# A change to a kernel

A Trainium2 kernel in Tile for eight cores. Each change is traced through the code before it is run; then its result is given, and at the end why.

## The inputs

From the reference program:

~~~python
D_MODEL = 1024
BATCH = 1
SEQ = 2048
DEPTH = 1
DEC_BATCH = 1
DEC_SEQ = 1024
PAST_LEN = 128
CONV_WIDTH = 512
CONV_KERNEL = 31
N_HEADS = 4
HEAD_DIM = 64
V_DIM = 2 * HEAD_DIM
ATTN_WIDTH = N_HEADS * V_DIM
QK_WIDTH = N_HEADS * 2 * HEAD_DIM
ROPE_THETA = 10000.0
Q_BLOCK = 128
ALPHA = (2.0 * DEPTH) ** 0.25
BETA = (8.0 * DEPTH) ** -0.25
LN_EPS = 1e-5
SPLIT_SIZES = (CONV_WIDTH, CONV_WIDTH, CONV_WIDTH,
               QK_WIDTH, QK_WIDTH, ATTN_WIDTH,
               ATTN_WIDTH,
               D_MODEL, D_MODEL)
IN_WIDTH = sum(SPLIT_SIZES)
SPLIT_POINTS = tuple(int(v) for v in np.cumsum(SPLIT_SIZES)[:-1])
kernel_name = "hybrid_conformer_diffattn_encoder"
_first_inputs = setup_float32
_narrow_inputs = setup_float32
~~~

The reference program's inputs, by name, type and shape, before any split over the cores:

~~~text
x_prompt: bfloat16 [1, 2048, 1024]
x_sample: bfloat16 [1, 1024, 1024]
w_in: bfloat16 [1, 1024, 5632]
b_in: bfloat16 [1, 5632]
conv_dw: bfloat16 [1, 31, 512]
conv_dw_b: bfloat16 [1, 512]
conv_ln_g: bfloat16 [1, 512]
conv_ln_b: bfloat16 [1, 512]
w_conv_proj: bfloat16 [1, 512, 1024]
b_conv_proj: bfloat16 [1, 1024]
lam_q1: bfloat16 [1, 64]
lam_k1: bfloat16 [1, 64]
lam_q2: bfloat16 [1, 64]
lam_k2: bfloat16 [1, 64]
subln_g: bfloat16 [1, 128]
w_attn_o: bfloat16 [1, 512, 1024]
w_out: bfloat16 [1, 1024, 1024]
b_out: bfloat16 [1, 1024]
ln_g: bfloat16 [1, 1024]
ln_b: bfloat16 [1, 1024]
~~~

## The kernel

This version passes the check below.

~~~python
import ml_dtypes
import numpy as np
import concourse.bass as bass
from concourse import mybir
from concourse.libnrt import PhysicalAddress, get_dma_mask_from_physical
from concourse.libnrt_rust import logical_to_physical_core_id
BF = mybir.dt.bfloat16
F32 = mybir.dt.float32
I32 = mybir.dt.int32
AF = mybir.ActivationFunctionType
ALU = mybir.AluOpType
X = mybir.AxisListType.X
NC = 8
SEQ, DSEQ, D = 2048, 1024, 1024
SP, SS = SEQ // NC, DSEQ // NC
T = SP + SS
HALO = 15
TH = T + 4 * HALO
TAPS = 31
CW = SP + 2 * HALO + SS + 2 * HALO
CN = CW - 2 * HALO
ALPHA = 2.0 ** 0.25
LAM_INIT = 0.2
EPS = 1e-5
OSC = 2.0 ** -20
OCLAMP = 3.0e19 * OSC
SSQ_MAX = 3.4028234663852886e38 * OSC * OSC
GROUPS = [list(range(8))]
C_GA, C_GB, C_CG, C_Q, C_K, C_V, C_AG, C_MC, C_MA = 0, 512, 1024, 1536, 2048, 2560, 3072, 3584, 4608
B_DWB, B_LNG, B_LNB, B_CP, B_SUB = 44, 48, 52, 56, 64
KS = 4 * SS
V1 = 4 * 129
VP = 2 * V1 + 4
ARMS = 512
NPE = 24
SAFE = 64.0 * 60.0 * 60.0
def input_shard_spec():
    return {}
def _tables():
    bf = ml_dtypes.bfloat16
    inv = 1.0 / np.power(10000.0, np.arange(0, 64, 2, dtype=np.float32) / 64.0)
    inv128 = np.tile(inv, 4)
    tab = np.zeros((NC, 128, 2 * T + 64), dtype=np.float32)
    for r in range(NC):
        pos = np.concatenate([r * SP + np.arange(SP), r * SS + np.arange(SS)]).astype(np.float32)
        ang = inv128[:, None] * pos[None, :]
        tab[r, :, 0:T] = np.cos(ang)
        tab[r, :, T:2 * T] = np.sin(ang)
        tab[r, :, 2 * T:2 * T + 60] = 1.0
        if r == 0:
            tab[r, :, 2 * T:2 * T + 15] = 0.0
            tab[r, :, 2 * T + 30:2 * T + 45] = 0.0
        if r == NC - 1:
            tab[r, :, 2 * T + 15:2 * T + 30] = 0.0
            tab[r, :, 2 * T + 45:2 * T + 60] = 0.0
    cst = np.zeros((128, 4, 128), dtype=np.float32)
    cst[:, 0, :] = np.eye(128)
    for p in range(128):
        c, d = divmod(p, 64)
        if d < 32:
            cst[c * 64 + d + 32, 1, p] = -1.0
        else:
            cst[c * 64 + d - 32, 1, p] = 1.0
    cst[0:64, 2, 0:64] = 1.0
    cst[64:128, 2, 64:128] = 1.0
    cst[:, 3, :] = 1.0 / 512.0
    return tab.astype(bf), cst.astype(bf)
def kernel(tc, ins, outs):
    nc = tc.nc
    tab_np, cst_np = _tables()
    tab_d = nc.inline_tensor(tab_np, name="pos_tables")
    cst_d = nc.inline_tensor(cst_np, name="const_mats")
    pid = nc.sync.partition_id()
    w_in = ins["w_in"][0]
    import contextlib
    with contextlib.ExitStack() as st:
        st.enter_context(tc.manual_schedule())
        def sbp(name, bufs=1):
            return st.enter_context(tc.sbuf_pool(name=name, bufs=bufs))
        cp = sbp("cp")
        wp = sbp("wp", 4)
        ep = sbp("ep", 4)
        tp = sbp("tp", 2)
        sp_ = sbp("small", 4)
        pg = st.enter_context(tc.psum_pool(name="pg", bufs=2))
        pss = st.enter_context(tc.psum_pool(name="pss", bufs=2))
        pso = st.enter_context(tc.psum_pool(name="pso", bufs=2))
        mode = [0, "gosgos"]
        def gt(dt=F32, n=512):
            k = mode[1][mode[0] % len(mode[1])]
            mode[0] += 1
            if k == "o":
                return pso.tile([128, n], dt, name="o")
            if k == "s":
                w = pss.tile([128, 2 * n], dt, name="s")
                return w[:, 0:n]
            return pg.tile([128, n], dt, name="g")
        xp, xs = ins["x_prompt"][0], ins["x_sample"][0]
        cst = cp.tile([128, 4, 128], BF, name="cst")
        nc.scalar.dma_start(out=cst[:], in_=cst_d[:])
        ident, perm, bones, omean = cst[:, 0, :], cst[:, 1, :], cst[:, 2, :], cst[:, 3, :]
        def wload(c0, q=None, parts=1):
            t = wp.tile([128, 8, 512], BF, name="w")
            src = w_in[:, c0:c0 + 512].rearrange("(a p) f -> p a f", p=128)
            n = 512 // parts
            for i in range(parts):
                (q or nc.sync).dma_start(out=t[:, :, i * n:(i + 1) * n], in_=src[:, :, i * n:(i + 1) * n])
            return t
        w_gb = wp.tile([128, 8, 512], BF, name="w")
        gsrc = w_in[:, C_GB:C_GB + 512].rearrange("(a p) f -> p a f", p=128)
        xn = cp.tile([128, 3, D], BF, name="xn")
        xh = ep.tile([128, D], BF, name="e")
        nc.scalar.dma_start(out=w_gb[:, 0:4, :], in_=gsrc[:, 0:4, :])
        nc.sync.dma_start(out=xn[:, 0, :], in_=xp[bass.ds(pid * SP, 128), :])
        nc.sync.dma_start(out=xn[:, 1, :], in_=xp[bass.ds(pid * SP + 128, 128), :])
        nc.sync.dma_start(out=xn[:, 2, :], in_=xs[bass.ds(pid * SS, 128), :])
        apid = nc.scalar.partition_id()
        nc.scalar.dma_start(out=xh[0:15, :], in_=xp[bass.ds((apid * SP + SEQ - HALO) % SEQ, HALO), :])
        nc.scalar.dma_start(out=xh[15:30, :], in_=xp[bass.ds((apid * SP + SP) % SEQ, HALO), :])
        nc.scalar.dma_start(out=xh[30:45, :], in_=xs[bass.ds((apid * SS + DSEQ - HALO) % DSEQ, HALO), :])
        nc.scalar.dma_start(out=xh[45:60, :], in_=xs[bass.ds((apid * SS + SS) % DSEQ, HALO), :])
        nc.sync.dma_start(out=w_gb[:, 4:8, :], in_=gsrc[:, 4:8, :])
        brow = cp.tile([128, 128], BF, name="brow")
        nc.vector.memset(brow[:], 0.0)
        def rowload(r0, ap, n):
            nc.gpsimd.dma_start(out=brow[r0:r0 + n, :], in_=ap.rearrange("(n p) -> n p", p=128))
        rowload(0, ins["b_in"][0], 44)
        rowload(B_DWB, ins["conv_dw_b"][0], 4)
        rowload(B_LNG, ins["conv_ln_g"][0], 4)
        rowload(B_LNB, ins["conv_ln_b"][0], 4)
        rowload(B_CP, ins["b_conv_proj"][0], 8)
        rowload(B_SUB, ins["subln_g"][0], 1)
        cdw = cp.tile([TAPS, 512], BF, name="cdw")
        nc.gpsimd.dma_start(out=cdw[:], in_=ins["conv_dw"][0])
        w_ga = wload(C_GA)
        tab = cp.tile([128, 2 * T + 64], BF, name="tab")
        nc.sync.dma_start(out=tab[:], in_=tab_d[bass.ds(pid, 1), :, :].rearrange("o p f -> p (o f)"))
        cosT, sinT, msk = tab[:, 0:T], tab[:, T:2 * T], tab[:, 2 * T:2 * T + 60]
        w_k = wload(C_K)
        w_v = wload(C_V)
        bcst = cp.tile([128, 512 + 3 * D], BF, name="bcst")
        nc.sync.dma_start(out=bcst[:, 0:512], in_=ins["b_in"][0, C_V:C_V + 512].partition_broadcast(128))
        lamv = cp.tile([128, 4, 64], BF, name="lamv")
        for i, n in enumerate(("lam_q1", "lam_k1", "lam_q2", "lam_k2")):
            nc.sync.dma_start(out=lamv[:, i, :], in_=ins[n][0].partition_broadcast(128))
        xT = cp.tile([128, 8, TH], BF, name="xT")
        for i in range(4):
            n = 128 if i < 3 else 60
            ps = gt(BF, 1024)
            for k in range(8):
                src = xn[:, i, k * 128:(k + 1) * 128] if i < 3 else xh[0:60, k * 128:(k + 1) * 128]
                nc.tensor.transpose(ps[:, k * 128:k * 128 + n], src, ident if i < 3 else cst[0:60, 0, 0:60])
            o, s = xT[:, :, i * 128:i * 128 + n], ps[:].rearrange("p (k t) -> p k t", k=8)[:, :, 0:n]
            nc.vector.tensor_copy(o[:, 0:4], s[:, 0:4])
            nc.scalar.copy(o[:, 4:8], s[:, 4:8])
        bT = cp.tile([128, 128], F32, name="bT")
        ps = gt(BF, 1024)
        nc.tensor.transpose(ps[:, 0:128], brow[:], ident)
        nc.vector.tensor_copy(bT[:], ps[:, 0:128])
        bTh = cp.tile([128, 128], F32, name="bTh")
        nc.vector.tensor_scalar(bTh[:], in0=bT[:], scalar1=0.5, scalar2=None, op0=ALU.mult)
        cw = cp.tile([128, 4, 32], F32, name="cw")
        ps = gt(BF, 1024)
        for a in range(4):
            nc.tensor.transpose(ps[:, a * 32:a * 32 + TAPS], cdw[:, a * 128:(a + 1) * 128], cst[0:TAPS, 0, 0:TAPS])
        nc.vector.tensor_copy(cw[:, :, 0:TAPS], ps[:, 0:128].rearrange("p (a t) -> p a t", a=4)[:, :, 0:TAPS])
        agsc = cp.tile([128, 1], F32, name="agsc")
        nc.vector.tensor_scalar(agsc[:], in0=bT[:, B_SUB:B_SUB + 1], scalar1=0.5 * (1.0 - LAM_INIT), scalar2=None, op0=ALU.mult)
        agb = cp.tile([128, 4], F32, name="agb")
        nc.vector.tensor_scalar(agb[:], in0=bT[:, C_AG // 128:C_AG // 128 + 4], scalar1=agsc[:], scalar2=None, op0=ALU.mult)
        cgb = cp.tile([128, 4], F32, name="cgb")
        nc.vector.tensor_scalar(cgb[:], in0=bT[:, C_CG // 128:C_CG // 128 + 4], scalar1=0.25, scalar2=None, op0=ALU.mult)
        mhalf = cp.tile([128, 1], F32, name="mhalf")
        nc.gpsimd.memset(mhalf[:], -0.5)
        def lam_setup():
            lp = sp_.tile([128, 2, 64], F32, name="lp", bufs=1)
            nc.vector.tensor_tensor(lp[:, 0, :], lamv[:, 0, :], lamv[:, 1, :], op=ALU.mult)
            nc.vector.tensor_tensor(lp[:, 1, :], lamv[:, 2, :], lamv[:, 3, :], op=ALU.mult)
            ls = sp_.tile([128, 2], F32, name="ls")
            nc.vector.tensor_reduce(ls[:], in_=lp[:], axis=X, op=ALU.add)
            le = sp_.tile([128, 2], F32, name="le")
            nc.scalar.activation(out=le[:], in_=ls[:], func=AF.Exp)
            nlam = cp.tile([128, 2], F32, name="nlam")
            nc.vector.memset(nlam[:, 0:1], OSC)
            nc.vector.tensor_scalar(nlam[:, 1:2], in0=le[:, 1:2], scalar1=le[:, 0:1], scalar2=-LAM_INIT, op0=ALU.subtract, op1=ALU.add)
            nc.vector.tensor_scalar(nlam[:, 1:2], in0=nlam[:, 1:2], scalar1=OSC, scalar2=None, op0=ALU.mult)
            return nlam
        def proj(wt, j, n):
            ps = gt()
            for k in range(8):
                nc.tensor.matmul(ps[:, 0:n], lhsT=wt[:, k, j * 128:(j + 1) * 128], rhs=xT[:, k, 0:n], start=k == 0, stop=k == 7)
            return ps
        def bcol(c0, j):
            return c0 // 128 + j
        u = cp.tile([128, 4, CW], BF, name="u")
        uh = cp.tile([128, 4, 60], BF, name="uh")
        def glu(a):
            ps = proj(w_gb, a, TH)
            tb = tp.tile([128, 512], F32, name="tb")
            i = bcol(C_GB, a)
            nc.scalar.activation(out=tb[:, 0:TH], in_=ps[:, 0:TH], func=AF.Tanh, scale=0.5, bias=bTh[:, i:i + 1])
            ps = proj(w_ga, a, TH)
            av = tp.tile([128, 512], F32, name="av")
            i = bcol(C_GA, a)
            nc.scalar.activation(out=av[:, 0:TH], in_=ps[:, 0:TH], func=AF.Identity, scale=0.5, bias=bTh[:, i:i + 1])
            nc.vector.scalar_tensor_tensor(u[:, a, 15:15 + SP], in0=tb[:, 0:SP], scalar=1.0, in1=av[:, 0:SP], op0=ALU.add, op1=ALU.mult)
            nc.vector.scalar_tensor_tensor(u[:, a, 301:301 + SS], in0=tb[:, SP:T], scalar=1.0, in1=av[:, SP:T], op0=ALU.add, op1=ALU.mult)
            nc.vector.scalar_tensor_tensor(uh[:, a, :], in0=tb[:, T:TH], scalar=1.0, in1=av[:, T:TH], op0=ALU.add, op1=ALU.mult)
            for j, o in enumerate((0, 15 + SP, 30 + SP, 45 + SP + SS)):
                nc.gpsimd.tensor_tensor(u[:, a, o:o + 15], uh[:, a, j * 15:j * 15 + 15], msk[:, j * 15:j * 15 + 15], op=ALU.mult)
        accs = [tp.tile([128, CN], F32, name=f"acc{a}", bufs=1) for a in range(4)]
        def taps(eng, a, n=TAPS):
            acc = accs[a]
            for j in range(n):
                if j == 0:
                    eng.tensor_scalar(acc[:], in0=u[:, a, 0:CN], scalar1=cw[:, a, 0:1], scalar2=bT[:, B_DWB + a:B_DWB + a + 1], op0=ALU.mult, op1=ALU.add)
                else:
                    eng.scalar_tensor_tensor(acc[:], in0=u[:, a, j:j + CN], scalar=cw[:, a, j:j + 1], in1=acc[:], op0=ALU.mult, op1=ALU.add)
                yield
        vq = []
        def run(q, n):
            while n and q:
                g = q.pop(0)
                try:
                    next(g)
                    q.append(g)
                    n -= 1
                except StopIteration:
                    pass
        def vec(n):
            run(vq, n)
        payk = cp.tile([128, 4 * SP], BF, name="payk")
        payv = cp.tile([128, VP], BF, name="payv")
        pays = cp.tile([128, KS + V1], BF, name="pays")
        qT = cp.tile([128, 4, T], BF, name="qT")
        qst = cp.tile([128, 4], F32, name="qst")
        kP = cp.tile([128, NC, 4 * SP], BF, name="kP")
        vP = cp.tile([128, NC, VP], BF, name="vP")
        kvS = cp.tile([128, NC, KS + V1], BF, name="kvS")
        pv3 = payv[:, 0:2 * V1].rearrange("p (t h e) -> p t h e", t=2, h=4)
        ps3 = pays[:, KS:KS + V1].rearrange("p (h e) -> p h e", h=4)
        nc.gpsimd.memset(pv3[:, :, :, 128:129], 1.0)
        nc.gpsimd.memset(ps3[:, :, 128:129], 1.0)
        def rope(wt, c0, h, dst, stat, eng):
            ps = proj(wt, h, T)
            kb = tp.tile([128, CN], BF, name="kb")
            i = bcol(c0, h)
            nc.scalar.activation(out=kb[:, 0:T], in_=ps[:, 0:T], func=AF.Identity, bias=bT[:, i:i + 1])
            t1 = tp.tile([128, CN], BF, name="t1")
            eng.tensor_tensor(t1[:, 0:T], kb[:, 0:T], cosT, op=ALU.mult)
            yield
            ps2 = gt()
            nc.tensor.matmul(ps2[:, 0:T], lhsT=perm, rhs=kb[:, 0:T], start=True, stop=True)
            t2 = tp.tile([128, CN], BF, name="t2")
            nc.vector.tensor_tensor(t2[:, 0:T], ps2[:, 0:T], sinT, op=ALU.mult)
            for o, c, n in dst:
                nc.vector.tensor_tensor(o, t1[:, c:c + n], t2[:, c:c + n], op=ALU.add)
            yield
            sq = tp.tile([128, CN], BF, name="sq")
            for o, c, n in dst:
                nc.scalar.activation(out=sq[:, c:c + n], in_=o, func=AF.Square)
            yield
            ps4 = gt()
            nc.tensor.matmul(ps4[:, 0:T], lhsT=bones, rhs=sq[:, 0:T], start=True, stop=True)
            nc.vector.tensor_reduce(stat, in_=ps4[:, 0:T], axis=X, op=ALU.max)
            yield
        def vproj(t):
            ps = gt()
            for k in range(8):
                nc.tensor.matmul(ps[:], lhsT=xT[:, k, t * 128:(t + 1) * 128], rhs=w_v[:, k, :], start=k == 0, stop=k == 7)
            dst = pv3[:, t, :, 0:128] if t < 2 else ps3[:, :, 0:128]
            nc.vector.tensor_tensor(dst, ps[:].rearrange("p (h e) -> p h e", h=4), bcst[:, 0:512].rearrange("p (h e) -> p h e", h=4), op=ALU.add)
        kst = cp.tile([128, 4], F32, name="kst")
        b_out, ln_g, ln_b = (bcst[:, 512 + i * D:512 + (i + 1) * D] for i in range(3))
        nc.gpsimd.dma_start(out=b_out, in_=ins["b_out"][0].partition_broadcast(128))
        for a in range(4):
            glu(a)
            if a == 0:
                nc.vector.tensor_scalar(b_out, in0=b_out, scalar1=1.0 / ALPHA, scalar2=None, op0=ALU.mult)
                for t in range(3):
                    nc.gpsimd.tensor_tensor(xn[:, t, :], xn[:, t, :], b_out, op=ALU.add)
            else:
                vq.append(taps(nc.vector, a, TAPS - NPE if a == 1 else TAPS))
                vec(4 if a < 3 else 2)
        w_q = wload(C_Q)
        w_cg = wload(C_CG)
        kr = []
        for h in range(4):
            kr.append(rope(w_k, C_K, h, [(payk[:, h * SP:(h + 1) * SP], 0, SP), (pays[:, h * SS:(h + 1) * SS], SP, SS)], kst[:, h:h + 1], nc.gpsimd))
            next(kr[h])
            if h >= 1:
                next(kr[h - 1])
            vec(1)
        w_ag = wload(C_AG)
        with tc.collective(replica_groups=GROUPS, shared_outs=[kP[:], vP[:], kvS[:]], sems=3) as cc:
            incs = []
            def bcast(n, o, i):
                incs.append(cc.remote_dma_broadcast_einops(o[:], i[:], remote_sem=cc.sems[n], repeat="R p f -> S p R f"))
            vproj(0)
            next(kr[3])
            vec(2)
            next(kr[0])
            next(kr[1])
            bcast(0, kP, payk)
            vproj(1)
            vec(2)
            next(kr[0])
            next(kr[1])
            next(kr[2])
            next(kr[3])
            vproj(2)
            next(kr[2])
            next(kr[3])
            nc.vector.tensor_scalar(payv[:, 2 * V1:VP], in0=kst[:], scalar1=1.02, scalar2=None, op0=ALU.mult)
            vec(2)
            bcast(1, vP, payv)
            bcast(2, kvS, pays)
            for n, o in enumerate((kP, vP, kvS)):
                cc.wait_inc(cc.sems[n], incs[n], acquire=[o[:]])
        for i, n in ((1, "ln_g"), (2, "ln_b")):
            nc.gpsimd.dma_start(out=bcst[:, 512 + i * D:512 + (i + 1) * D], in_=ins[n][0].partition_broadcast(128))
        dgs = {}
        def conv_diag(a, j0):
            n = TAPS - j0
            cwb = sp_.tile([128, TAPS, 1], BF, name="cwb", bufs=2)
            nc.vector.tensor_copy(cwb[:, j0:TAPS, 0], cw[:, a, j0:TAPS])
            dg = wp.tile([128, 4096], BF, name="w") if a == 0 else cp.tile([128, n * 128], BF, name="dg1")
            dgs[a] = dg[:, 0:n * 128].rearrange("p (j q) -> p j q", j=n)
            nc.gpsimd.tensor_tensor(dgs[a], ident.unsqueeze(1).to_broadcast([128, n, 128]), cwb[:, j0:TAPS, :].to_broadcast([128, n, 128]), op=ALU.mult)
        def conv_pe(a, j0):
            ps = gt()
            for j in range(j0, TAPS):
                nc.tensor.matmul(ps[:, 0:CN], lhsT=dgs[a][:, j - j0, :], rhs=u[:, a, j:j + CN], start=j == j0, stop=j == TAPS - 1)
            if j0 == 0:
                nc.scalar.activation(out=accs[a][:], in_=ps[:, 0:CN], func=AF.Identity, bias=bT[:, B_DWB + a:B_DWB + a + 1])
            else:
                nc.vector.tensor_tensor(accs[a][:], ps[:, 0:CN], accs[a][:], op=ALU.add)
        qr = []
        for h in range(4):
            qr.append(rope(w_q, C_Q, h, [(qT[:, h, :], 0, T)], qst[:, h:h + 1], nc.gpsimd))
            next(qr[h])
            if h >= 1:
                next(qr[h - 1])
            vec(1)
        nlam = lam_setup()
        cg = cp.tile([128, 4, T], BF, name="cg")
        ag = cp.tile([128, 4, T], BF, name="ag")
        def gate(wt, c0, j, dst, hscale, hbias):
            ps = proj(wt, j, T)
            t = tp.tile([128, 512], F32, name="tb")
            i = bcol(c0, j)
            nc.scalar.activation(out=t[:, 0:T], in_=ps[:, 0:T], func=AF.Tanh, scale=0.5, bias=bTh[:, i:i + 1])
            hh = tp.tile([128, 512], F32, name="av")
            nc.scalar.activation(out=hh[:, 0:T], in_=ps[:, 0:T], func=AF.Identity, scale=hscale, bias=hbias)
            nc.vector.scalar_tensor_tensor(dst, in0=t[:, 0:T], scalar=1.0, in1=hh[:, 0:T], op0=ALU.add, op1=ALU.mult)
        sig = cp.tile([128, 16, T], BF, name="sig")
        oc = cp.tile([128, 3, 2, 128], F32, name="oc")
        ss = cp.tile([128, 3, 4], F32, name="ss")
        slow = cp.tile([128, 3, 4, 128], BF, name="slow")
        nc.gpsimd.memset(slow[:], 0.0)
        flagf = cp.tile([128, 1], F32, name="flagf")
        flk = []
        flagt = cp.tile([1, 1], I32, name="flagt")
        oT = cp.tile([128, 4, T], BF, name="oT")
        ones = cp.tile([1, 128], BF, name="ones")
        nc.gpsimd.memset(ones[:], 1.0)
        kP4 = kP[:].rearrange("p r (h t) -> p r h t", h=4)
        kS4 = kvS[:, :, 0:KS].rearrange("p r (h t) -> p r h t", h=4)
        vP5 = vP[:, :, 0:2 * V1].rearrange("p r (t h e) -> p r t h e", t=2, h=4)
        vS5 = kvS[:, :, KS:KS + V1].rearrange("p r (t h e) -> p r t h e", t=1, h=4)
        kmb = sp_.tile([128, 1], BF, name="kmb")
        def flag1():
            km = sp_.tile([128, 4], F32, name="km")
            nc.vector.tensor_reduce(km[:], in_=vP[:, :, 2 * V1:VP].rearrange("p r h -> p h r"), axis=X, op=ALU.max)
            nc.vector.tensor_tensor(km[:], km[:], qst[:], op=ALU.mult)
            km1 = sp_.tile([128, 1], F32, name="km1")
            nc.vector.tensor_reduce(km1[:], in_=km[:], axis=X, op=ALU.max)
            nc.vector.tensor_scalar(kmb[:], in0=km1[:], scalar1=1.02, scalar2=None, op0=ALU.mult)
        def flag2():
            psf = gt(BF, 1024)
            nc.tensor.transpose(psf[0:1, 0:128], kmb[:], ident)
            kmx = sp_.tile([1, 1], BF, name="kmx")
            nc.vector.tensor_reduce(kmx[:], in_=psf[0:1, 0:128], axis=X, op=ALU.max)
            nc.vector.tensor_scalar(flagt[:], in0=kmx[:], scalar1=SAFE, scalar2=None, op0=ALU.is_lt)
            flk.append(kmx)
        def flag3():
            psb = gt()
            nc.tensor.matmul(psb[:, 0:1], lhsT=ones[:], rhs=flk[0][:], start=True, stop=True)
            nc.vector.tensor_scalar(flagf[:], in0=psb[:, 0:1], scalar1=SAFE, scalar2=None, op0=ALU.is_lt)
        def geom(prompt):
            nq = SP if prompt else SS
            k4, v5 = (kP4, vP5) if prompt else (kS4, vS5)
            return nq, 0 if prompt else SP, k4, v5, nq // 128, 512 // nq
        def normalize(oe, t, h):
            o2 = oe[:, 0:258].rearrange("p (c e) -> p c e", c=2)
            r = sp_.tile([128, 2], F32, name="r")
            nc.vector.reciprocal(r[:].rearrange("p (c o) -> p c o", o=1), o2[:, :, 128:129])
            nc.vector.tensor_tensor(r[:], r[:], nlam[:], op=ALU.mult)
            tmp = sp_.tile([128, 128], F32, name="otmp", bufs=2)
            nc.vector.tensor_scalar(tmp[:], in0=o2[:, 1, 0:128], scalar1=r[:, 1:2], scalar2=None, op0=ALU.mult)
            nc.vector.scalar_tensor_tensor(oc[:, t, h % 2, :], in0=o2[:, 0, 0:128], scalar=r[:, 0:1], in1=tmp[:], op0=ALU.mult, op1=ALU.add)
            nc.vector.tensor_scalar(oc[:, t, h % 2, :], in0=oc[:, t, h % 2, :], scalar1=OCLAMP, scalar2=-OCLAMP, op0=ALU.min, op1=ALU.max)
        def fin_sq(t0, t1, h):
            for t in range(t0, t1):
                sq = sp_.tile([128, 128], F32, name="osq", bufs=2)
                nc.scalar.activation(out=sq[:], in_=oc[:, t, h % 2, :], func=AF.Square, accum_out=ss[:, t, h:h + 1])
        fins = {}
        def fin_stat(t0, t1, h):
            n = t1 - t0
            fin = sp_.tile([128, 2], F32, name="fin")
            rr = sp_.tile([128, 2], F32, name="rr")
            nc.vector.tensor_scalar(fin[:, 0:n], in0=ss[:, t0:t1, h], scalar1=SSQ_MAX, scalar2=None, op0=ALU.is_le)
            nc.vector.tensor_scalar(rr[:, 0:n], in0=ss[:, t0:t1, h], scalar1=1.0 / 128.0, scalar2=EPS * OSC * OSC, op0=ALU.mult, op1=ALU.add)
            nc.gpsimd.tensor_tensor(rr[:, 0:n], rr[:, 0:n], mhalf[:].to_broadcast([128, n]), op=ALU.pow)
            fins[0] = (fin, rr)
        def fin_on(t0, t1, h, fast=True):
            fin, rr = fins[0]
            n = t1 - t0
            if fast:
                nc.vector.scalar_tensor_tensor(rr[:, 0:n], in0=rr[:, 0:n], scalar=flagf[:], in1=fin[:, 0:n], op0=ALU.mult, op1=ALU.mult)
                on = tp.tile([128, 2, 128], BF, name="on")
            else:
                nc.vector.tensor_tensor(rr[:, 0:n], rr[:, 0:n], fin[:, 0:n], op=ALU.mult)
                on = slow[:, t0:t1, h, :]
            for t in range(t0, t1):
                (nc.vector if fast else nc.gpsimd).tensor_scalar(on[:, t - t0, :], in0=oc[:, t, h % 2, :], scalar1=rr[:, t - t0:t - t0 + 1], scalar2=None, op0=ALU.mult)
            fins[1] = on
        def fin_tr(t0, t1, h):
            on = fins[1]
            ps = gt()
            for t in range(t0, t1):
                o = ps[:, (t - t0) * 128:(t - t0 + 1) * 128]
                nc.tensor.matmul(o, lhsT=on[:, t - t0, :], rhs=ident, start=True, stop=False)
                nc.tensor.matmul(o, lhsT=slow[:, t, h, :], rhs=ident, start=False, stop=True)
            c = slice(t0 * 128, t1 * 128)
            nc.vector.tensor_tensor(oT[:, h, c], ps[:, 0:(t1 - t0) * 128], ag[:, h, c], op=ALU.mult)
        def fallback():
            flag = nc.values_load(flagt[0:1, 0:1], min_val=0, max_val=1)
            with tc.If(flag == 0):
                for prompt in (False, True):
                    nq, q0, k4, v5, nqt, per = geom(prompt)
                    nr = 4 // nqt
                    ng = NC // nr
                    t0 = 0 if prompt else 2
                    for h in range(4):
                        for qt in range(nqt):
                            o = pso.tile([128, 512], F32, name="o")
                            for c in range(2):
                                ch = slice(c * 64, c * 64 + 64)
                                lq = qT[ch, h, q0 + qt * 128:q0 + (qt + 1) * 128]
                                mx = sp_.tile([128, 4], F32, name="mx")
                                def scores(g):
                                    s = pg.tile([128, 512], F32, name="g")
                                    nc.tensor.matmul(s[:].rearrange("p (r t) -> p r t", r=nr), lhsT=lq, rhs=k4[ch, g * nr:(g + 1) * nr, h, :], start=True, stop=True)
                                    return s
                                for g in range(ng):
                                    s = scores(g)
                                    nc.vector.tensor_reduce(mx[:, g:g + 1], in_=s[:], axis=X, op=ALU.max)
                                nm = sp_.tile([128, 1], F32, name="nm")
                                nc.vector.tensor_reduce(nm[:], in_=mx[:, 0:ng], axis=X, op=ALU.max)
                                nc.vector.tensor_scalar(nm[:], in0=nm[:], scalar1=-0.125, scalar2=None, op0=ALU.mult)
                                for g in range(ng):
                                    s = scores(g)
                                    e = ep.tile([128, 2, 512], BF, name="e")
                                    nc.scalar.activation(out=e[:, 0, :], in_=s[:], func=AF.Exp, scale=0.125, bias=nm[:])
                                    pt = pg.tile([128, 1024], BF, name="g")
                                    for b in range(4):
                                        nc.tensor.transpose(pt[:, b * 128:(b + 1) * 128], e[:, 0, b * 128:(b + 1) * 128], ident)
                                    nc.vector.tensor_copy(e[:, 1, :], pt[:, 0:512])
                                    for b in range(4):
                                        r, tt = g * nr + b // nqt, b % nqt
                                        nc.tensor.matmul(o[:, c * 129:(c + 1) * 129], lhsT=e[:, 1, b * 128:(b + 1) * 128], rhs=v5[:, r, tt, h, :], start=c == 0 and g == 0 and b == 0, stop=c == 1 and g == ng - 1 and b == 3, skip_group_check=True)
                            normalize(o, t0 + qt, h)
                        fin_sq(t0, t0 + nqt, h)
                        fin_stat(t0, t0 + nqt, h)
                        fin_on(t0, t0 + nqt, h, fast=False)
        conv_diag(0, 0)
        conv_diag(1, TAPS - NPE)
        wms = [wload(C_MC)]
        for j in range(4):
            gate(w_cg, C_CG, j, cg[:, j, :], 0.25, cgb[:, j:j + 1])
            if j == 0:
                next(qr[3])
                next(qr[0])
            elif j == 1:
                next(qr[1])
            elif j == 2:
                next(qr[0])
                next(qr[2])
            else:
                next(qr[1])
                next(qr[3])
            vec(1)
        wms.append(wload(C_MC + 512))
        for j in range(4):
            gate(w_ag, C_AG, j, ag[:, j, :], agsc[:], agb[:, j:j + 1])
            if j == 0:
                next(qr[2])
            elif j == 1:
                next(qr[3])
                flag1()
            elif j == 2:
                flag2()
            elif j == 3:
                flag3()
            vec(1 if j != 3 else 0)
        wms.append(wload(C_MA))
        conv_pe(0, 0)
        conv_pe(1, TAPS - NPE)
        wms.append(wload(C_MA + 512))
        vec(7)
        qz = cp.tile([128, 4, T], BF, name="qz")
        nc.vector.tensor_scalar(qz[:], in0=qT[:], scalar1=flagf[:], scalar2=None, op0=ALU.mult)
        fallback()
        mode[1] = "g"
        mps = [None]
        def mgate_half(i):
            g = i // 2
            if i % 2 == 0:
                mps[0] = gt()
            ps = mps[0]
            for k in range(4 * (i % 2), 4 * (i % 2) + 4):
                nc.tensor.matmul(ps[:, 0:T], lhsT=wms[g // 4][:, k, (g % 4) * 128:(g % 4 + 1) * 128], rhs=xT[:, k, 0:T], start=k == 0, stop=k == 7)
            if i % 2 == 1:
                t = tp.tile([128, 512], F32, name="tb")
                c = bcol(C_MC, g)
                nc.scalar.activation(out=t[:, 0:T], in_=ps[:, 0:T], func=AF.Tanh, scale=0.5, bias=bTh[:, c:c + 1])
                nc.gpsimd.tensor_scalar(sig[:, g, :], in0=t[:, 0:T], scalar1=0.5, scalar2=0.5, op0=ALU.mult, op1=ALU.add)
        uf = u[:, :, 0:T]
        ln = {}
        ln["cb"] = [None] * 4
        def ln_copy(a):
            cb = tp.tile([128, CN], BF, name="t2" if a % 2 else "sq")
            if a == 3:
                nc.scalar.copy(cb[:], accs[a][:])
            else:
                nc.gpsimd.tensor_copy(cb[:], accs[a][:])
            ln["cb"][a] = cb
        def ln_mean():
            psm = gt()
            for a in range(4):
                nc.tensor.matmul(psm[:, 0:CN], lhsT=omean, rhs=ln["cb"][a][:], start=a == 0, stop=a == 3)
            mean = tp.tile([128, CN], F32, name="mean", bufs=1)
            nc.vector.tensor_copy(mean[:], psm[:, 0:CN])
            ln["mean"] = mean
            ln["sq"] = []
        def ln_sub(a):
            (nc.vector if a else nc.gpsimd).tensor_tensor(accs[a][:], accs[a][:], ln["mean"][:], op=ALU.subtract)
        def ln_sq(a):
            sq = tp.tile([128, CN], BF, name="kb" if a % 2 else "t1")
            if a == 0:
                nc.gpsimd.tensor_tensor(sq[:], accs[a][:], accs[a][:], op=ALU.mult)
            else:
                nc.scalar.activation(out=sq[:], in_=accs[a][:], func=AF.Square)
            ln["sq"].append(sq)
        def ln_var():
            psv = gt()
            for s, o in enumerate((0, 128, SP + 30)):
                for a in range(4):
                    nc.tensor.matmul(psv[:, s:s + 1], lhsT=ln["sq"][a][:, o:o + 128], rhs=omean[:, 0:1], start=a == 0, stop=a == 3)
            rv = sp_.tile([128, 3], F32, name="rv")
            nc.vector.tensor_scalar(rv[:], in0=psv[:, 0:3], scalar1=EPS, scalar2=None, op0=ALU.add)
            nc.gpsimd.tensor_tensor(rv[:], rv[:], mhalf[:].to_broadcast([128, 3]), op=ALU.pow)
            ln["rv"] = rv
        def ln_diag():
            rv = ln["rv"]
            nc.vector.tensor_scalar(rv[:], in0=rv[:], scalar1=512.0, scalar2=None, op0=ALU.mult)
            ln["dr"] = []
            for s in range(3):
                dr = tp.tile([128, 128], BF, name="dr", bufs=3)
                nc.vector.tensor_scalar(dr[:], in0=ident, scalar1=rv[:, s:s + 1], scalar2=None, op0=ALU.mult)
                ln["dr"].append(dr)
        def ln_rstd():
            psr = gt()
            for s in range(3):
                nc.tensor.matmul(psr[:, s * 128:(s + 1) * 128], lhsT=omean, rhs=ln["dr"][s][:], start=True, stop=True)
            rst = tp.tile([128, T], BF, name="rst", bufs=1)
            nc.vector.tensor_copy(rst[:], psr[:, 0:T])
            ln["rst"] = rst
        def ln_hat(a):
            rst = ln["rst"]
            gcol, bc = bT[:, B_LNG + a:B_LNG + a + 1], bT[:, B_LNB + a:B_LNB + a + 1]
            xhat = tp.tile([128, T], BF, name="xhat")
            nc.gpsimd.tensor_tensor(xhat[:, 0:SP], accs[a][:, 0:SP], rst[:, 0:SP], op=ALU.mult)
            nc.gpsimd.tensor_tensor(xhat[:, SP:T], accs[a][:, SP + 30:CN], rst[:, SP:T], op=ALU.mult)
            hl = tp.tile([128, T], BF, name="hl", bufs=4)
            nc.gpsimd.tensor_scalar(hl[:], in0=xhat[:], scalar1=gcol, scalar2=bc, op0=ALU.mult, op1=ALU.add)
            ln["hl", a] = hl
        def ln_tanh(a):
            t = tp.tile([128, 512], F32, name="av")
            nc.scalar.activation(out=t[:, 0:T], in_=ln["hl", a][:], func=AF.Tanh, scale=0.5)
            ln["t", a] = t
        def ln_post(a):
            hl, t = ln["hl", a], ln["t", a]
            nc.vector.scalar_tensor_tensor(hl[:], in0=t[:, 0:T], scalar=1.0, in1=hl[:], op0=ALU.add, op1=ALU.mult)
            nc.vector.tensor_tensor(uf[:, a, :], hl[:], cg[:, a, :], op=ALU.mult)
        mc = sig[:, 0:8, :]
        wl = {}
        def load_cp():
            wl["cp"] = wp.tile([128, 4, D], BF, name="w")
            nc.sync.dma_start(out=wl["cp"][:], in_=ins["w_conv_proj"][0].rearrange("(a p) f -> p a f", p=128))
        def load_ao():
            wl["ao"] = wp.tile([128, 4, D], BF, name="w")
            nc.sync.dma_start(out=wl["ao"][:], in_=ins["w_attn_o"][0].rearrange("(a p) f -> p a f", p=128))
        def load_o(hf):
            wl[hf] = wp.tile([128, 8, 512], BF, name="w")
            nc.sync.dma_start(out=wl[hf][:], in_=ins["w_out"][0][:, hf * 512:(hf + 1) * 512].rearrange("(a p) f -> p a f", p=128))
        def yconv(d):
            ps = gt()
            for k in range(4):
                nc.tensor.matmul(ps[:, 0:T], lhsT=wl["cp"][:, k, d * 128:(d + 1) * 128], rhs=uf[:, k, :], start=k == 0, stop=k == 3)
            nc.vector.scalar_tensor_tensor(mc[:, d, :], in0=ps[:, 0:T], scalar=bT[:, B_CP + d:B_CP + d + 1], in1=sig[:, d, :], op0=ALU.add, op1=ALU.mult)
        mg = cp.tile([128, 8, T], BF, name="mg")
        yps = {}
        def yattn_mm(t, b, k0=0, k1=4):
            if k0 == 0:
                yps[t, b] = gt()
            ps = yps[t, b]
            for i in range(4):
                d = 4 * b + i
                for k in range(k0, k1):
                    nc.tensor.matmul(ps[:, i * 128:(i + 1) * 128], lhsT=wl["ao"][:, k, d * 128:(d + 1) * 128], rhs=oT[:, k, t * 128:(t + 1) * 128], start=k == 0 and i == 0, stop=k == 3 and i == 3, skip_group_check=True)
        def yattn_out(t, b):
            c, r = slice(t * 128, (t + 1) * 128), slice(4 * b, 4 * b + 4)
            ya = tp.tile([128, 4, 128], BF, name="ya")
            nc.vector.tensor_tensor(ya[:], yps[t, b][:].rearrange("p (d q) -> p d q", d=4), sig[:, 8 + 4 * b:12 + 4 * b, c], op=ALU.mult)
            nc.vector.tensor_tensor(mg[:, r, c], ya[:], mc[:, r, c], op=ALU.add)
        def yattn(t, b):
            yattn_mm(t, b)
            yattn_out(t, b)
        epst = cp.tile([128, 1], F32, name="epst")
        nc.gpsimd.memset(epst[:], EPS)
        zt = {}
        def out_mm(t, q):
            hf = q // 2
            if q == 0:
                zt[t] = [[tp.tile([128, 512], F32, name=n) for n in ("tb", "av")], sp_.tile([128, 2, 6], F32, name="bs"), None]
            if q % 2 == 0:
                zt[t][2] = gt()
            for k in range(4 * (q % 2), 4 * (q % 2) + 4):
                nc.tensor.matmul(zt[t][2][:], lhsT=mg[:, k, t * 128:(t + 1) * 128], rhs=wl[hf][:, k, :], start=k == 0, stop=k == 7)
        def out_z(t, hf):
            z, bs, ps = zt[t]
            nc.vector.scalar_tensor_tensor(z[hf][:], in0=xn[:, t, hf * 512:(hf + 1) * 512], scalar=ALPHA, in1=ps[:], op0=ALU.mult, op1=ALU.add)
            nc.vector.bn_stats(out=bs[:, hf, :], in_=z[hf][:])
        def out_stat(t):
            mv = sp_.tile([128, 2], F32, name="mv")
            nc.vector.bn_aggr(out=mv[:], in_=zt[t][1][:])
            rs = sp_.tile([128, 2], F32, name="rs")
            nc.vector.tensor_scalar(rs[:, 1:2], in0=mv[:, 1:2], scalar1=EPS, scalar2=None, op0=ALU.add)
            nc.gpsimd.tensor_tensor(rs[:, 0:1], rs[:, 1:2], mhalf[:], op=ALU.pow)
            zt[t] += [mv, rs]
        halfs = (slice(0, 512), slice(512, 1024))
        def out_ln(t):
            z, bs, ps, mv, rs = zt[t]
            ob = xn[:, t, :]
            nb = sp_.tile([128, 1], F32, name="nb")
            nc.vector.tensor_scalar(nb[:], in0=mv[:, 0:1], scalar1=rs[:, 0:1], scalar2=-1.0, op0=ALU.mult, op1=ALU.mult)
            for hf, s in enumerate(halfs):
                nc.scalar.activation(out=ob[:, s], in_=z[hf][:], func=AF.Identity, scale=rs[:, 0:1], bias=nb[:])
            for s in halfs:
                nc.gpsimd.tensor_tensor(ob[:, s], ob[:, s], ln_g[:, s], op=ALU.mult)
                nc.gpsimd.tensor_tensor(ob[:, s], ob[:, s], ln_b[:, s], op=ALU.add)
        def out_ln_dve(t):
            z, bs, ps, mv, rs = zt[t]
            ob = xn[:, t, :]
            for hf, s in enumerate(halfs):
                nc.vector.scalar_tensor_tensor(z[hf][:], in0=z[hf][:], scalar=mv[:, 0:1], in1=ln_g[:, s], op0=ALU.subtract, op1=ALU.mult)
            for hf, s in enumerate(halfs):
                nc.vector.scalar_tensor_tensor(ob[:, s], in0=z[hf][:], scalar=rs[:, 0:1], in1=ln_b[:, s], op0=ALU.mult, op1=ALU.add)
        g2 = nc.dram_tensor("gather_s", [NC, 128, D], BF)
        g0 = nc.dram_tensor("gather_p0", [NC, 128, D], BF)
        gS, gP0 = g2[:, :, :], g0[:, :, :]
        gP1 = kvS[:, :, 0:D]
        out_p = outs[0][0].rearrange("(r i p) f -> i r p f", r=NC, i=2)
        out_s = outs[1][0].rearrange("(r p) f -> r p f", r=NC)
        pieces = {
            2: [(0, xn[:, 2, :], lambda r: gS[r], gS, out_s)],
            0: [(1, xn[:, 0, :], lambda r: gP0[r], gP0, out_p[0])],
            1: [(2 + i, xn[i * 64:i * 64 + 64, 1, :], (lambda r, i=i: gP1[i * 64:i * 64 + 64, r, :]), gP1[i * 64:i * 64 + 64],
                 out_p[1][:, i * 64:i * 64 + 64, :].rearrange("r p f -> p r f")) for i in range(2)],
        }
        def send(t):
            cc = ccs[0]
            for arm in tc.SwitchCoreId([mybir.EngineType.Pool, mybir.EngineType.SP], n=ARMS):
                rank = arm.logical % NC
                chip = [logical_to_physical_core_id(arm.logical - rank + r, arm.node_id_4) for r in range(NC)]
                to = PhysicalAddress.from_phys(chip[0], node_id=arm.node_id_4)
                masks = [get_dma_mask_from_physical(p, chip[0]) for p in chip]
                for n, ob, dst, buf, o in pieces[t]:
                    cc.remote_dma(dst(rank), ob, remote_sem=cc.sems[n], pid=to.pnc, routing_id=to.rid, dma_engine_mask=masks[rank])
                if rank == 0:
                    for n, ob, dst, buf, o in pieces[t]:
                        cc.wait_inc(cc.sems[n], sum(m.bit_count() for m in masks), acquire=[buf])
                        nc.sync.dma_start(out=o, in_=buf)
        later = {}
        def at(n, f, *a):
            later.setdefault(n, []).append((f, a))
        seq = [(2, h, g) for h in range(4) for g in range(2)] + [(t, h, g) for t in range(2) for h in range(4) for g in range(4)]
        NG = {0: 4, 1: 4, 2: 2}
        M1 = 29
        for i in range(32):
            at(i * M1 // 32, mgate_half, i)
        at(M1 * 10 // 32, load_cp)
        at(M1 * 18 // 32, load_ao)
        at(M1 * 26 // 32, load_o, 0)
        at(M1, load_o, 1)
        fill = [(yconv, d) for d in range(8)]
        for t in (2, 0):
            fill += [(yattn, t, 0), (yattn, t, 1)]
            fill += [(out_mm, t, 0), (out_mm, t, 1), (out_mm, t, 2), (out_mm, t, 3)]
        L0 = 14
        at(L0 - 4, ln_copy, 0)
        at(L0, vec, 200)
        for a in (1, 2, 3):
            at(L0, ln_copy, a)
        at(L0 + 2, ln_mean)
        for a in range(4):
            at(L0 + 2 + a // 2, ln_sub, a)
            at(L0 + 3 + a // 2, ln_sq, a)
        at(L0 + 6, ln_var)
        at(L0 + 7, ln_diag)
        at(L0 + 8, ln_rstd)
        for a in range(4):
            at(L0 + 9 + a, ln_hat, a)
            at(L0 + 10 + a, ln_tanh, a)
            at(L0 + 11 + a, ln_post, a)
        F0 = L0 + 14
        for i, (f, *a) in enumerate(fill):
            n = F0 + i * (40 - F0) // len(fill)
            at(n, f, *a)
            if f is out_mm:
                t, q = a
                if q % 2:
                    at(n, out_z, t, q // 2)
                if q == 3:
                    at(n, out_stat, t)
                    if t == 2:
                        at(n + 1, out_ln, t)
                        at(n + 1, send, t)
        def qk(n):
            t, h, g = seq[n]
            s = pss.tile([128, 2, 4, 128], F32, name="s")
            for i in range(4):
                r, tt = (g * 4 + i, 0) if t == 2 else divmod(g * 4 + i, 2)
                for c in range(2):
                    k4 = kS4 if t == 2 else kP4
                    nc.tensor.matmul(s[:, c, i, :], lhsT=k4[c * 64:c * 64 + 64, r, h, tt * 128:(tt + 1) * 128], rhs=qz[c * 64:c * 64 + 64, h, t * 128:(t + 1) * 128], start=True, stop=True)
            e = ep.tile([128, 2, 4, 128], BF, name="e")
            nc.scalar.activation(out=e[:], in_=s[:], func=AF.Exp, scale=0.125)
            return e
        os = {}
        def pv(n, e):
            t, h, g = seq[n]
            if g == 0:
                os[0] = pso.tile([128, 512], F32, name="o")
            for i in range(4):
                r, tt = (g * 4 + i, 0) if t == 2 else divmod(g * 4 + i, 2)
                v5 = vS5 if t == 2 else vP5
                for c in range(2):
                    nc.tensor.matmul(os[0][:, c * 129:(c + 1) * 129], lhsT=e[:, c, i, :], rhs=v5[:, r, tt, h, :], start=g == 0 and i == 0 and c == 0, stop=g == NG[t] - 1 and i == 3 and c == 1, skip_group_check=True)
            if g == NG[t] - 1:
                normalize(os[0], t, h)
                if n < len(seq) - 1:
                    for f, m in ((fin_sq, 1), (fin_stat, 2), (fin_on, 3), (fin_tr, 4 if t == 1 else 6)):
                        at(n + m, f, t, t + 1, h)
        def events(n):
            for f, a in later.pop(n, []):
                f(*a)
        ccs = []
        for n in range(0, len(seq), 2):
            if n == 12:
                ccs.append(st.enter_context(tc.collective(replica_groups=GROUPS, shared_outs=[gS, gP0, gP1], sems=4)))
            e0 = qk(n)
            e1 = qk(n + 1)
            events(n)
            pv(n, e0)
            vec(2 if n < 8 else 3)
            events(n + 1)
            pv(n + 1, e1)
            vec(2 if n < 8 else 3)
        n = len(seq)
        mode[1] = "sg"
        fin_sq(1, 2, 3)
        fin_stat(1, 2, 3)
        fin_on(1, 2, 3)
        yattn_mm(1, 0, 0, 3)
        yattn_mm(1, 1, 0, 3)
        fin_tr(1, 2, 3)
        assert not later, later
        for b in range(2):
            yattn_mm(1, b, 3, 4)
        for b in range(2):
            yattn_out(1, b)
        out_ln_dve(0)
        send(0)
        for q in range(4):
            out_mm(1, q)
            if q % 2:
                out_z(1, q // 2)
        out_stat(1)
        out_ln_dve(1)
        send(1)
~~~

## The check

Each version is built for the chip and then run in the instruction-level simulator with its race detector on. The run must end, and the outputs must be finite and agree with the reference within bounds. A version can fail by a data race, a semaphore race, a deadlock, NaN or inf, wrong values, a read of memory that it has not written, or a refusal by the build. The simulator fills memory that was never written with NaN and refuses most reads of bytes that still belong to an earlier tile. Tile gives a tile its slot at its first write; tiles of one tag take their slots in the order in which the code first writes them, while other ready work may be reordered; a deadlock over slots is found when the kernel is built.

## Change 1, to the kernel above

~~~diff
--- before.py
+++ after.py
@@ -331,6 +331,8 @@
             ps = gt()
             for j in range(j0, TAPS):
                 nc.tensor.matmul(ps[:, 0:CN], lhsT=dgs[a][:, j - j0, :], rhs=u[:, a, j:j + CN], start=j == j0, stop=j == TAPS - 1)
+            return ps
+        def conv_evac(a, j0, ps):
             if j0 == 0:
                 nc.scalar.activation(out=accs[a][:], in_=ps[:, 0:CN], func=AF.Identity, bias=bT[:, B_DWB + a:B_DWB + a + 1])
             else:
@@ -423,15 +425,17 @@
                 nc.vector.tensor_tensor(rr[:, 0:n], rr[:, 0:n], fin[:, 0:n], op=ALU.mult)
                 on = slow[:, t0:t1, h, :]
             for t in range(t0, t1):
-                (nc.vector if fast else nc.gpsimd).tensor_scalar(on[:, t - t0, :], in0=oc[:, t, h % 2, :], scalar1=rr[:, t - t0:t - t0 + 1], scalar2=None, op0=ALU.mult)
+                if fast:
+                    nc.vector.scalar_tensor_tensor(on[:, t - t0, :], in0=oc[:, t, h % 2, :], scalar=rr[:, t - t0:t - t0 + 1], in1=slow[:, t, h, :], op0=ALU.mult, op1=ALU.add)
+                    continue
+                nc.gpsimd.tensor_scalar(on[:, t - t0, :], in0=oc[:, t, h % 2, :], scalar1=rr[:, t - t0:t - t0 + 1], scalar2=None, op0=ALU.mult)
             fins[1] = on
         def fin_tr(t0, t1, h):
             on = fins[1]
             ps = gt()
             for t in range(t0, t1):
                 o = ps[:, (t - t0) * 128:(t - t0 + 1) * 128]
-                nc.tensor.matmul(o, lhsT=on[:, t - t0, :], rhs=ident, start=True, stop=False)
-                nc.tensor.matmul(o, lhsT=slow[:, t, h, :], rhs=ident, start=False, stop=True)
+                nc.tensor.matmul(o, lhsT=on[:, t - t0, :], rhs=ident, start=True, stop=True)
             c = slice(t0 * 128, t1 * 128)
             nc.vector.tensor_tensor(oT[:, h, c], ps[:, 0:(t1 - t0) * 128], ag[:, h, c], op=ALU.mult)
         def fallback():
@@ -505,13 +509,15 @@
                 flag3()
             vec(1 if j != 3 else 0)
         wms.append(wload(C_MA))
-        conv_pe(0, 0)
-        conv_pe(1, TAPS - NPE)
-        wms.append(wload(C_MA + 512))
-        vec(7)
         qz = cp.tile([128, 4, T], BF, name="qz")
         nc.vector.tensor_scalar(qz[:], in0=qT[:], scalar1=flagf[:], scalar2=None, op0=ALU.mult)
+        ps0 = conv_pe(0, 0)
+        wms.append(wload(C_MA + 512))
         fallback()
+        conv_evac(0, 0, ps0)
+        vec(5)
+        conv_evac(1, TAPS - NPE, conv_pe(1, TAPS - NPE))
+        vec(3)
         mode[1] = "g"
         mps = [None]
         def mgate_half(i):
@@ -639,10 +645,16 @@
                 zt[t][2] = gt()
             for k in range(4 * (q % 2), 4 * (q % 2) + 4):
                 nc.tensor.matmul(zt[t][2][:], lhsT=mg[:, k, t * 128:(t + 1) * 128], rhs=wl[hf][:, k, :], start=k == 0, stop=k == 7)
+        def out_z2(t, hf):
+            z, bs, ps = zt[t]
+            def fz():
+                nc.vector.scalar_tensor_tensor(z[hf][:], in0=xn[:, t, hf * 512:(hf + 1) * 512], scalar=ALPHA, in1=ps[:], op0=ALU.mult, op1=ALU.add)
+            def fb():
+                nc.vector.bn_stats(out=bs[:, hf, :], in_=z[hf][:])
+            return fz, fb
         def out_z(t, hf):
-            z, bs, ps = zt[t]
-            nc.vector.scalar_tensor_tensor(z[hf][:], in0=xn[:, t, hf * 512:(hf + 1) * 512], scalar=ALPHA, in1=ps[:], op0=ALU.mult, op1=ALU.add)
-            nc.vector.bn_stats(out=bs[:, hf, :], in_=z[hf][:])
+            for f in out_z2(t, hf):
+                f()
         def out_stat(t):
             mv = sp_.tile([128, 2], F32, name="mv")
             nc.vector.bn_aggr(out=mv[:], in_=zt[t][1][:])
@@ -651,16 +663,22 @@
             nc.gpsimd.tensor_tensor(rs[:, 0:1], rs[:, 1:2], mhalf[:], op=ALU.pow)
             zt[t] += [mv, rs]
         halfs = (slice(0, 512), slice(512, 1024))
-        def out_ln(t):
+        def out_norm(t):
             z, bs, ps, mv, rs = zt[t]
             ob = xn[:, t, :]
             nb = sp_.tile([128, 1], F32, name="nb")
             nc.vector.tensor_scalar(nb[:], in0=mv[:, 0:1], scalar1=rs[:, 0:1], scalar2=-1.0, op0=ALU.mult, op1=ALU.mult)
             for hf, s in enumerate(halfs):
                 nc.scalar.activation(out=ob[:, s], in_=z[hf][:], func=AF.Identity, scale=rs[:, 0:1], bias=nb[:])
+        def out_gb(t, eng):
+            ob = xn[:, t, :]
             for s in halfs:
-                nc.gpsimd.tensor_tensor(ob[:, s], ob[:, s], ln_g[:, s], op=ALU.mult)
-                nc.gpsimd.tensor_tensor(ob[:, s], ob[:, s], ln_b[:, s], op=ALU.add)
+                eng.tensor_tensor(ob[:, s], ob[:, s], ln_g[:, s], op=ALU.mult)
+            for s in halfs:
+                eng.tensor_tensor(ob[:, s], ob[:, s], ln_b[:, s], op=ALU.add)
+        def out_ln(t):
+            out_norm(t)
+            out_gb(t, nc.gpsimd)
         def out_ln_dve(t):
             z, bs, ps, mv, rs = zt[t]
             ob = xn[:, t, :]
@@ -725,9 +743,11 @@
             at(L0 + 9 + a, ln_hat, a)
             at(L0 + 10 + a, ln_tanh, a)
             at(L0 + 11 + a, ln_post, a)
-        F0 = L0 + 14
+        F0 = L0 + 15
         for i, (f, *a) in enumerate(fill):
             n = F0 + i * (40 - F0) // len(fill)
+            if i >= len(fill) - 2:
+                break
             at(n, f, *a)
             if f is out_mm:
                 t, q = a
@@ -783,16 +803,23 @@
         mode[1] = "sg"
         fin_sq(1, 2, 3)
         fin_stat(1, 2, 3)
+        out_mm(0, 2)
+        out_mm(0, 3)
+        z0, b0 = out_z2(0, 1)
+        z0()
         fin_on(1, 2, 3)
+        b0()
+        out_stat(0)
         yattn_mm(1, 0, 0, 3)
         yattn_mm(1, 1, 0, 3)
         fin_tr(1, 2, 3)
         assert not later, later
+        out_norm(0)
         for b in range(2):
             yattn_mm(1, b, 3, 4)
         for b in range(2):
             yattn_out(1, b)
-        out_ln_dve(0)
+        out_gb(0, nc.vector)
         send(0)
         for q in range(4):
             out_mm(1, q)
~~~

### Trace

1. Hunks in order.
 - `conv_pe` now returns its PSUM tile; `conv_evac(a, j0, ps)` holds the evacuation into `accs[a]`.
 - Fast `fin_on` becomes one `scalar_tensor_tensor` with `slow[:, t, h, :]` as addend; `fin_tr` loses the second matmul.
 - `qz` moves before the convolution; `ps0` lives across `fallback()`; conv 1 moves after it; `vec(7)` becomes `vec(5)` and `vec(3)`.
 - `out_z` splits into two closures from `out_z2`; `out_ln` into `out_norm` and `out_gb`.
 - `F0` goes from 28 to 29, and the last two `fill` items are dropped.
 - The tail gains `out_mm(0, 2)`, `out_mm(0, 3)`, `z0`, `b0`, `out_stat(0)`, `out_norm(0)`; `out_gb(0, nc.vector)` replaces `out_ln_dve(0)`.

2. Which PSUM tag does `ps0` take? `gt` calls before it: 4 in the xT loop, 1 for `bT`, 1 for `cw` (6); glu 4×2 (14); k ropes 4×3 (26); `vproj` 3 (29); q ropes 12 (41); gates 8 (49); `flag2` and `flag3` (51). The q count holds: each generator reaches its fourth `next`, the last being `qr[3]` in the ag loop at j=1. So `ps0` is call index 51, 51 mod 6 = 3, and "gosgos"[3] is "g". It holds one of the two `pg` slots while `fallback()` writes tiles of that same tag.

3. Does the `If` body then starve? Its reader, `conv_evac(0, 0, ps0)`, comes after the `If`, so that slot cannot return inside. One slot remains; gates and flag tiles of tag g have had their readers issued. In the maximum loop, `s = scores(g)` is read by `tensor_reduce` before the next `scores`. In the second loop, `s` is read by the Exp before `pt` is first written, and `pt` is read by `tensor_copy` before the next `s`. At most one g tile need be live at any point: first trip g=0, middle, and last g=3 alike (g=1 for the sample stream). `o` comes from `pso`, a different tag. Slots come from a pool of free ones, so one circulating slot suffices, with less overlap. Only a strict rotation insisting on `ps0`'s slot would hang; the printed lines do not show one. This remains the riskiest place.

4. Does keeping `ps0` across the branch expose it to another write? Its bank belongs to a live tile, and the fallback tiles use the other pg bank and the pso banks. The Trainium skill's PSUM page says a `first_mm` matmul clears bits only in its own 2 KiB bank and written quadrants, so the group is untouched, and it is complete (j=30 has stop) before the branch.

5. Weight slots, tag w, 4 buffers: w_gb, w_ga, w_k, w_v, w_q, w_cg, w_ag, dg0, then wms 0 to 3. The twelfth tile, `C_MA + 512`, needs dg0's slot if reuse is in order. `conv_pe(0, 0)` is written ahead of that `wload`, so dg0's last reader is already issued. Conv 1 reads `dg1` in `cp`, unaffected by its later position.

6. `accs[1]` order: `conv_evac(1, 7, ...)` adds PSUM to `accs[1]`. The generator for a=1 does 7 taps, the first being an overwrite. It has been first in `vq` since glu(1), where `vec(4)` runs j=0 to 3, so the overwrite precedes. Any remaining tap only adds, so order does not change the sum, and all are on Vector with Tile's dependences. Before `ln_copy(0)` at event 10, `accs[0]` is written only by `conv_evac(0, ...)`. Later taps are flushed by `vec(200)` at event 14 before `ln_copy` 1 to 3.

7. `qz` early: it reads `qT`, finished by the ropes' second step, and `flagf` from `flag3`, called at j=3 of the ag loop. Both writers precede.

8. Fast `fin_on`: `on = oc * rr + slow`. For t0=0,1,2 with t1=t0+1 the index `on[:, 0, :]` is right and `slow[:, t, h, :]` is the block formerly added by the matmul. `slow` is zeroed by memset and, when the flag is 0, filled inside the branch; then `rr` carries the factor 0 and `oc` is clamped finite. With flag 1 the addend is 0. All operands are SBUF, one fp32 and one bf16 tensor with a [128,1] scalar: legal on Vector. `fin_tr` with a single start-and-stop matmul overwrites its columns. The rounding differs only below bf16 level in the normal case, where adding 0 changes nothing.

9. Event schedule: n = 29 + i*11//20. i=0 gives 29, i=8 gives 33, i=10 34, i=13 36, i=17 38. `ln_post(3)` is at 28 and the last `mgate_half` at 28*… = 31*29//32 = 28, both before yconv at 29. `load_o(1)` at 29 precedes its use at 35. yattn(0, 0) at 36 needs `oT` for t=0, h=3, whose `fin_tr` is at 23+6 = 29. Dropped items are i=18 and 19, exactly `out_mm(0,2)` and `out_mm(0,3)`. `out_ln(2)` and `send(2)` land at 37, below 40, so `assert not later` holds. Across 34 to 36 one g tile is held by `out_mm` halves while the other serves `fin_tr`; each held tile has its `out_z` issued before its slot is wanted again.

10. Tail: `zt[0]` has three entries when `out_z2(0, 1)` unpacks it, and five after `out_stat(0)`, as `out_norm` needs. `z0` writes z[1] before `b0` reads it, and half 0's statistics were made at 38, so `bn_aggr` sees both halves. `z0` reads `xn[:, 0, 512:]` before `out_norm(0)` overwrites it. `fins` is untouched by the interleaved calls, so `fin_on(1, 2, 3)` pairs with its own `fin_stat`.

11. Tail PSUM: `gt` alternates s and g over six tiles: out_mm(0), two yattn, fin_tr, two out_mm(1). At most two share a tag before the earlier one's reader is issued; out_mm(0)'s tile is released by `z0`, and yattn tiles by `yattn_out` before out_mm(1) starts. The tb and av tiles of t=1 reuse those of t=2, whose `out_ln` is at 37. No wait circle here.

12. `out_gb(0, nc.vector)` multiplies by `ln_g` and adds `ln_b` in place in bf16, the same arithmetic as t=2's Pool path, all in SBUF. `send(0)` follows it, so its DMA source is the final value; semaphore numbers and the send order 2, 0, 1 are unchanged.

13. Weighing: no certain fault was met. The riskiest access is the fallback's g tiles beside a held `ps0`; it closes because `tensor_reduce`, the Exp and `tensor_copy` each release the remaining slot before the next first write. The forecast is a pass, with a slot deadlock as the residual risk.

Verdict before the run: it passes the check (chance of passing: 75 in 100).

### Result

The version deadlocked.

~~~text
concourse.bass_interp.DeadlockException: Deadlock detected!
Tile g_855 (needed by I-852, BassTileConditionalBlock from kernel.py::443) is waiting for a slot of tag 'g' (without tag= or offset=, a tile's tag is its name) of pool 'pg' (bufs=2); only 1 of that tag's slots is held (by g_804), but this control-flow block can't start until as many are free as its body uses.
If the tiles on a line above must be live at the same time, raise bufs= for their tag or give some of them another tag.
Core 0, ins I-2489, InstActivation from kernel.py::337 deadlocked waiting for instruction I-852, BassTileConditionalBlock from kernel.py::443 to start in instruction I-2489
Core 0, ins I-2490, InstTensorScalarPtr from kernel.py::218 deadlocked waiting for instruction I-852, BassTileConditionalBlock from kernel.py::443 to start in instruction I-2490
Core 0, ins I-2491, InstTensorScalarPtr from kernel.py::218 deadlocked waiting for instruction I-2490, InstTensorScalarPtr from kernel.py::218 to start in instruction I-2491
Core 0, ins I-2492, InstTensorScalarPtr from kernel.py::218 deadlocked waiting for instruction I-2490, InstTensorScalarPtr from kernel.py::218 to complete in instruction I-2492
Core 0, ins I-2496, In
~~~

## Trying a fix

The message names tile g_855, needed by block I-852 (the `If`). Tag g of pool `pg` has two slots and g_804 holds one; the block starts only when as many are free as its body uses, here both. Step 3's one circulating slot is not enough. By step 2's count, g_804 is `ps0`. Its reader, Activation I-2489 in `conv_evac(0, 0, ps0)`, waits for I-852, a circle set off by moving that evacuation behind `fallback()`. The text is cut at I-2496. `ps0` needs a tag the body never writes: `s`. One forced `gt` call keeps the count. Separately, fast `fin_on` now puts `slow` into `on`, but for t=2 `fin_tr` at n+6 follows the next head's `fin_on` at n+5, so it takes that head's `fins[1]`; keying by (t0, h) pairs them.

~~~diff
--- before.py
+++ after.py
@@ -430,7 +430,7 @@
                     continue
                 nc.gpsimd.tensor_scalar(on[:, t - t0, :], in0=oc[:, t, h % 2, :], scalar1=rr[:, t - t0:t - t0 + 1], scalar2=None, op0=ALU.mult)
-            fins[1] = on
+            fins[1, t0, h] = on
         def fin_tr(t0, t1, h):
-            on = fins[1]
+            on = fins[1, t0, h]
             ps = gt()
             for t in range(t0, t1):
@@ -512,5 +512,7 @@
         qz = cp.tile([128, 4, T], BF, name="qz")
         nc.vector.tensor_scalar(qz[:], in0=qT[:], scalar1=flagf[:], scalar2=None, op0=ALU.mult)
+        mode[1] = "s"
         ps0 = conv_pe(0, 0)
+        mode[1] = "gosgos"
         wms.append(wload(C_MA + 512))
         fallback()
~~~

The body writes only `g` and `o` PSUM tiles, so both tags are free at the branch while `ps0` keeps one `s` slot until its Activation, before `qk(0)`. No bank is added, and 414 columns fit one bank. Call 52 still gives conv 1 tag `o`. Keyed entries keep at most two `on` tiles live: head 0's is read at event 7, before head 2's write at 8. The tail's interleaving, unreached so far, is the remaining risk. Chance of passing: 85 in 100.

The patched version passed the check.

The pass confirms that `ps0` outside tag g closes the deadlock; the patched version was not run on a chip. It cures the cycle and keeps the matmuls of `conv_pe(0, 0)` ahead of the branch and their evacuation behind it, giving up only one `s` slot across the block. The `fins` keys mend a mispairing that the printed order shows, already in the first kernel, which passed.

## Why change 1 failed

The deciding rule is in the message: a control-flow block "can't start until as many are free as its body uses", so the wait does not depend on how the body would reuse a freed slot. In the first kernel `conv_pe` evacuated its own tile ahead of `fallback()`, so no g tile was held with its release behind the block.

On a chip. The build stops while the instructions are being ordered, so no program exists and nothing reaches a chip.

The trace in hindsight. Step 3 went wrong. It asked the right question and had the right tag from step 2, but closed on "one circulating slot suffices, with less overlap". That walks the body as if its tiles took slots one by one while it runs. A Tile `If` is scheduled as one discrete unit, and the slots that its new tiles take must be free before it starts. The exact entry condition is printed only in the message.

Step 3's later line, that only a strict rotation would hang, is also false: no rotation was needed. Step 4's remark that the fallback tiles use "the other pg bank" falls with it, since the block never starts, and step 13 repeats the false closure.

Step 8 follows `slow` into `on` but not `on` to its reader. For heads 0 to 2 of t=2 the single entry `fins[1]` is overwritten by the next head's `fin_on` at n+5, before `fin_tr` reads it at n+6. In the first kernel the `slow` block was still taken by its own `h`; the change puts it into the mispaired tile too. The patched version keys the entry.

Step 6 says that the generator for a=1 has been first in `vq` since glu(1). That is wrong, since `run` puts each generator back at the end of the queue, but `vec(4)` in the a=1 pass still runs its overwrite first, so the step's conclusion stands.

To carry over. When a change keeps a pool tile that the body does not use live across a Tile `If`, check whether the body uses the same tag: all the slots that the body's new tiles use must be free before the block starts, so a tile whose release is written after the block can close a cycle even if the body could run on fewer slots.
